# A change to a kernel

A Trainium2 kernel in raw Bass. Each change is traced through the code before it is run; then its result is given, and at the end why.

## The inputs

From the reference program:

~~~python
D_MODEL = 1024
BATCH = 1
SEQ = 256
DEPTH = 2
D_MIX = D_MODEL
HEAD_DIM = 64
A_HEADS = 6
A_DIM = A_HEADS * HEAD_DIM
IDX_HEADS = 4
IDX_DIM = 64
TOPK_MAX = 256
Q_BLOCK = 128
B_HEADS = 6
B_DK = 64
B_DV = 64
B_DIM = B_HEADS * B_DV
HGRN_CHUNK = 64
C_GROUPS = 4
C_DIM = D_MIX - A_DIM - B_DIM
C_GROUP_DIM = C_DIM // C_GROUPS
C_CHUNK = 128
ROPE_THETA = 10000.0
F_DENSE = 2816
N_EXPERTS = 8
TOP_K = 2
F_EXPERT = 3584
N_DENSE = (DEPTH + 1) // 2
N_MOE = DEPTH // 2
EPS = 1e-6
IN_WIDTHS = (A_DIM, HEAD_DIM, HEAD_DIM, IDX_HEADS * IDX_DIM, IDX_DIM, IDX_HEADS, B_HEADS * B_DK, B_HEADS * B_DK, B_HEADS * B_DV, B_HEADS * B_DV, 2 * C_DIM)
IN_DIM = sum(IN_WIDTHS)
N_HEADS = 16
HEAD_DIM_2 = D_MODEL // N_HEADS
HD = N_HEADS * HEAD_DIM_2
ROT_DIM = HEAD_DIM_2 // 4
ROPE_THETA_2 = 500000.0
N_KV_GROUPS = 2
HEADS_PER_GROUP = N_HEADS // N_KV_GROUPS
CMP_LEN = 32
CMP_STRIDE = 16
CMP_HIDDEN = 256
SLC_LEN = 64
SLC_TOPK = 16
WIN = 512
D_FF = 2816
CONV_W = 3
RMS_EPS = 1e-6
def setup_inputs(seed=0):
    out = dict(first_inputs(seed))
    for name, value in second_inputs(seed + 1).items():
        if name != "x":
            out[name + "_2"] = value
    return out
def setup_inputs(seed=0):
    import zlib
    import numpy as np
    out = dict(_drawn_inputs(seed))
    spreads = {}
    factors = {'hgrn_out_norm': 5.776,
     'gmlp_vnorm_g': 6.969,
     'gmlp_vnorm_b': 5.397,
     'gmlp_b_s': 8.0,
     'a_norm_2': 4.771,
     'a_b_f_2': 2.905,
     'a_q_gain_2': 8.0,
     'a_k_gain_2': 7.431,
     'kv_norm_2': 8.0,
     'kc_pe_2': 8.0,
     'vc_pe_2': 62.87,
     'kc_gain_2': 22.422,
     'ks_gain_2': 8.0,
     'kw_gain_2': 8.0,
     'b_norm_2': 8.0,
     'b_b_gate_2': 47.689,
     'b_q_gain_2': 8.0,
     'f_norm_2': 2.732,
     'f_conv_b_2': 5.722}
    for name, (base, spread) in spreads.items():
        noise = np.random.default_rng([zlib.crc32(name.encode()), seed]).standard_normal(out[name].shape)
        drawn = base * np.exp(spread * noise) if base else spread * noise
        out[name] = __import__('jax').numpy.asarray(drawn.astype(out[name].dtype))
    for name, factor in factors.items():
        out[name] = (out[name] * factor).astype(out[name].dtype)
    return out
~~~

## The kernel

This version passes the check below. Parts that the changes do not touch are left out, as marked.

~~~python
from contextlib import ExitStack, contextmanager
import numpy as np
import concourse.bass as bass
from concourse import mybir
F32 = mybir.dt.float32
F32R = mybir.dt.float32r
I32 = mybir.dt.int32
U32 = mybir.dt.uint32
ALU = mybir.AluOpType
ACT = mybir.ActivationFunctionType
AX = mybir.AxisListType
P = 128
D = 1024
KC = D // P
T = 256
TB = T // P
HD = 64
EPS = 1e-6
NEG = -1e30
GONE = -3e38
# ... lines 21 to 28 left out
HEADS2 = 16
FA_DIM = 3 * D + HEADS2
# ... lines 31 to 34 left out
FG = 512
# ... lines 36 to 40 left out
LEVELS = 7
# ... lines 42 to 49 left out
C_IOTA = C_INV2 + 8
C_E = C_IOTA + P
C_LM = C_E + (LEVELS + 2) * P
C_END = C_LM + LEVELS * P
# ... lines 54 to 87 left out
        for kind, nh, W, turn in parts:
# ... lines 89 to 105 left out
class Counts:
    def __init__(self, eng):
        self.eng, self.waited, self.signalled, self.turns = eng, {}, {}, []
# ... lines 109 to 113 left out
    def got(self, sem, k=1):
        self.waited[sem] = self.waited.get(sem, 0) + k
        return self._value(self.waited[sem], sem)
    def sent(self, sem, k=1):
        self.signalled[sem] = self.signalled.get(sem, 0) + k
        return self._value(self.signalled[sem], sem)
    @contextmanager
    def loop(self, n, rates):
        before = (dict(self.waited), dict(self.signalled))
# ... lines 123 to 131 left out
def build(nc, a, consts, out):
    with ExitStack() as ctx:
        def semaphore(name):
            return ctx.enter_context(nc.semaphore(name))
# ... lines 136 to 167 left out
        w_used = semaphore("w_used")
# ... lines 169 to 172 left out
        root_in = semaphore("root_in")
        root_out = semaphore("root_out")
# ... lines 175 to 179 left out
        att_trcopied = semaphore("att_trcopied")
# ... lines 181 to 195 left out
        lf_abs = semaphore("lf_abs")
        lf_exp = semaphore("lf_exp")
        lf_ln = semaphore("lf_ln")
# ... lines 199 to 222 left out
        lin_evac = semaphore("lin_evac")
# ... lines 224 to 233 left out
        heads_ready = semaphore("heads_ready")
# ... lines 235 to 243 left out
        spatial = semaphore("spatial")
        router_logits = semaphore("router_logits")
        router_rows = semaphore("router_rows")
# ... lines 247 to 252 stand in the diff
        kc_normed = semaphore("kc_normed")
        dve_step = semaphore("dve_step")
        stored = semaphore("stored")
# ... lines 256 to 272 left out
        with nc.sbuf_tensor("raw", [P, RAW, SLOT], F32) as raw:
# ... lines 274 to 278 left out
        with nc.sbuf_tensor("cond_wide", [P, KC, P], F32) as cond_wide, nc.sbuf_tensor("gate_sums", [P, D], F32) as gate_sums:
# ... lines 280 to 282 left out
        X = sb("X", [P, TB, D])
        Zf = sb("Z", [P, TB * FA_DIM])
        mix = sb("mix", [P, TB, D])
        const = sb("const", [P, C_END])
        small = sb("small", [P, 704])
        lp = sb("lp", [P, 576])
        arena = sb("arena", [P, 11520])
        ps = ctx.enter_context(nc.psum_tensor("ps", [P, 8, 512], F32))
        ident = const[:, C_ID:C_ID + P]
        ones = const[:, C_M01 + P:C_M01 + 2 * P]
        def zrows(width):
            return Zf[:, 0:TB * width].rearrange("p (b n) -> p b n", b=TB)
# ... lines 295 to 311 left out
        stat_a = sm(32)
        stat_b = sm(32)
# ... lines 314 to 337 left out
        fa_logf = sm(32, b=2)
        fa_c = sm(32, b=2)
# ... lines 340 to 356 left out
        ar.at = a1
        h_QK = ar(1536)
        h_W = ar(1536, i=2)
        ar.at = a1 + 6144
# ... lines 361 to 365 left out
        h_t3 = Cut(arena, 9472)(384, b=1)
        h_lb = Cut(arena, 10752)(768, b=2)
        h_O = Cut(arena, a1)(768, b=2)
        h_sq = Cut(arena, a1 + 768)(768, b=2)
        ar.at = a1 + 3072
# ... lines 371 to 374 left out
        ar.at = 0
# ... lines 376 to 379 left out
        b2 = ar.at
        attP2 = ar(1024)
        attT2 = ar(1024)
# ... lines 383 to 388 stand in the diff
        ar(1024)
        nqT = [ar(512), ar(512)]
        attP2c, attT2c = ar(1024), ar(1024)
        ar.at = b2
# ... lines 393 to 396 left out
        ar.at = b2
# ... lines 398 to 429 left out
        both = [("heads", 4, 66, None)] * 2
# ... lines 431 to 446 left out
        ar.at = a1
# ... lines 448 to 462 left out
        qg, kg = lp[:, 0:64], lp[:, 64:128]
        bf_b = lp[:, 128:144]
# ... lines 465 to 470 left out
        def linear_slots(w, n):
            got = []
            for f0 in range(0, n, FG):
                nf = min(FG, n - f0)
                nk = KC if nf <= FG // 2 else KC // 2
                got += [(nk, nf, rows(w, c, nk, f0, nf)) for c in range(0, KC, nk)]
            return got
        block = ctx.enter_context(nc.Block())
        def linears():
            s = {}
            for l in range(2):
                for half in range(2):
                    s[f"ada{l}{half}"] = linear_slots(a["w_ada"][l, :, half * 3 * D:(half + 1) * 3 * D], 3 * D)
                s[f"in{l}"] = linear_slots(a["w_in"][l], IN_DIM)
                s[f"out{l}"] = linear_slots(a["w_out"][l], D)
                s[f"own{l}"] = s[f"ada{l}0"][8:]
                s[f"ada{l}0"] = s[f"ada{l}0"][:8]
# ... lines 488 to 493 stand in the diff
                w = a[f"{n}c_w1_2"]
                s[f"{n}c"] = [(8, 256, rows(w, 0, 8, 0, 256)), (8, 256, rows(w, 8, 8, 0, 256))]
            s["nsa_in"] = linear_slots(a["b_w_in_2"][0], NSA_DIM)
            s["nsa_out"] = linear_slots(a["b_w_out_2"][0], D)
# ... lines 498 to 500 left out
        ORDER = ["ada00", "own0", "in0", "ada01", "out0", "gate0", "ffn0", "ada10", "own1", "in1", "ada11", "out1", "gate1", "over", "moe",
                 "fa_in", "fa_out", "conv0", "kv", "nsa_in", "kc", "vc", "nsa_out", "conv1"]
# ... lines 503 to 509 left out
        LEN, BASE = [], {}
# ... lines 511 to 525 left out
        def _(sp):
# ... lines 527 to 529 left out
            def load(src, nk, nf):
# ... lines 531 to 534 left out
                dst = raw[:, r, 0:nk * nf].rearrange("p (k f) -> p k f", k=nk)
                sp.dma_start(dst, src).then_inc(raw_full[r], 16)
# ... lines 537 to 591 left out
            sp.dma_start(out[0].rearrange("(b p) n -> p b n", p=P), X[:, :, :]).then_inc(stored, 16)
            sp.wait_ge(stored, 16)
        @block.gpsimd
        def _(pool):
            counts = Counts(pool)
            got, sent = counts.got, counts.sent
            def load(dst, src, sem, **how):
                pool.dma_start(dst, src, **how).then_inc(sem, 16)
# ... lines 600 to 665 left out
        def _(act):
# ... lines 667 to 681 left out
            def upto(k):
                while n[0] <= min(k, stop[0] - 1):
                    split()
            def linear(name):
                upto(BASE[name] + len(SL[name]) - 1 + HI - 1)
# ... lines 687 to 738 left out
            def square_sums(src):
                for b in range(TB):
                    act.wait_ge(x_ready, got(x_ready))
                    act.activation(H[:, b, :], src[:, b, :], ACT.Square, accum_out=sumsq[:, b:b + 1]).then_inc(sumsq_ready, 1)
            def root(x, times=1):
                for _ in range(times):
                    act.wait_ge(root_in, got(root_in))
                    act.activation(x, x, ACT.Sqrt).then_inc(root_out, 1)
# ... lines 747 to 750 left out
            def attend(at, bufs, Ts, places_of, heads=()):
                heads = iter(heads)
                def exps(i):
                    _, nh, W = at.parts[i]
                    s = at.nth[i]
                    act.wait_ge(att_centred, at.scored(i))
                    for h in range(nh):
                        x = bufs[s % 3][:, h * 256:h * 256 + W]
                        last = act.activation(x, x, ACT.Exp, bias=negmax[:, s % 4, h:h + 1],
                                              accum_out=rowsum[:, s % 4, h:h + 1])
                    last.then_inc(att_exp, 1)
                def copies(i):
                    kind, nh, W = at.parts[i]
                    s = at.nth[i]
                    found = ps[:, 6:8, :].rearrange("p k n -> p (k n)")
                    act.wait_ge(att_tr, at.all(i))
                    if kind == "heads":
                        dst, last_use = next(heads)
                        if last_use is not None:
                            act.wait_ge(att_scores, at.scored(last_use))
                        act.activation(dst[0:W, :], found[0:W, 0:nh * T], ACT.Copy).then_inc(att_trcopied, 1)
                        return
                    if s >= 2:
                        act.wait_ge(att_out, at.scored(i) - 2)
                    kw = min(W, P)
                    n_cols = nh * ((W + P - 1) // P) * P
                    act.activation(Ts[s % 2][0:kw, 0:n_cols], found[0:kw, 0:n_cols], ACT.Copy).then_inc(att_trcopied, 1)
                def out_high(i):
                    act.wait_ge(att_out, at.scored(i))
                    o = at.outs(i) - 1
                    hi, _ = places_of(i)
                    act.activation(hi, ps[:, 2 + o % 2, 0:at.parts[i][1] * HD].rearrange("p (k t) -> p k t", t=P),
                                   ACT.Copy).then_inc(att_high, 1)
                n = len(at.parts)
                for i in range(at.lead):
                    copies(i)
                for k in range(n + 5):
                    if 0 <= k - 1 < n and at.parts[k - 1][0] != "heads":
                        exps(k - 1)
                    if at.lead <= k - 3 < n:
                        copies(k - 3)
                    if k >= 5 and at.last[k - 5]:
                        out_high(k - 5)
            def copy_heads(dst, banks, rows_):
                act.wait_ge(heads_tr, got(heads_tr))
                for k, (bank, w) in enumerate(banks):
                    act.activation(dst[0:rows_, 512 * k:512 * k + w], ps[0:rows_, bank, 0:w], ACT.Copy).then_inc(heads_sb, 1)
# ... lines 798 to 831 left out
            def cond_columns():
                act.wait_ge(cond_ready, got(cond_ready))
                act.activation(xT_hi[:, 0:4, :].rearrange("p a (b m) -> p (a b) m", b=2),
                                         condT.unsqueeze(2).to_broadcast([P, KC, P]), ACT.Copy).then_inc(cond_hi, 1)
# ... lines 836 to 846 left out
            def whole_sums(l, groups):
                for g in groups:
                    act.wait_ge(w_used, whole_slot(l, 2 * g + 1) + 1)
                    dst = gate_sums[:, 512 * g - 2048:512 * g - 1536] if g >= 4 else arena[:, 512 * g:512 * g + 512]
                    act.activation(dst, ps[:, WHOLE_BANKS[g], :], ACT.Copy).then_inc(ada_sums, 1)
            def log_of_sigmoid(t):
                act.wait_ge(lf_abs, got(lf_abs))
                act.activation(t, t, ACT.Exp, scale=-1.0).then_inc(lf_exp, 1)
                act.wait_ge(lf_exp, sent(lf_exp))
                act.activation(t, t, ACT.Ln, bias=ones[:, 0:1]).then_inc(lf_ln, 1)
            for l in range(2):
# ... lines 858 to 877 left out
                act.activation(h_kk, z[:, :, BF:BF + BD], ACT.Sigmoid, scale=-1.0).then_inc(kk_ready, 1)
# ... lines 879 to 883 left out
                act.wait_ge(lin_evac, 10 + 12 * l)
# ... lines 885 to 890 left out
                for level in range(LEVELS + 1):
                    act.wait_ge(decay_sum, got(decay_sum))
                    if level >= 2:
                        act.wait_ge(level_prod, (LEVELS + 2) * l + level)
# ... lines 895 to 923 left out
                        act.wait_ge(w_hi_ready, split_by_now + MOE_SLOTS)
                    stop[0] = len(LEN)
                    experts(main_pass, BASE["moe"])
# ... lines 927 to 935 stand in the diff
            def conv_layer(name):
                act.wait_ge(conv_tr, got(conv_tr))
# ... lines 938 to 942 left out
            linear("kv")
            to_columns(bank=4)
            root(stat_a[:, 0:8])
# ... lines 946 to 957 left out
            act.activation(zn[:, :, D:NSA_DIM], zn[:, :, D:NSA_DIM], ACT.Sigmoid).then_inc(gates_sig, 1)
# ... lines 959 to 976 left out
        def _(pe):
# ... lines 978 to 990 left out
            def linear(name, blocks=TB, cond=False, between={}):
                f = gi = 0
                slots = SL[name]
                i = 0
                while i < len(slots):
                    nk, nf, _ = slots[i]
                    per = KC // nk
                    if gi >= 2:
                        pe.wait_ge(lin_evac, got(lin_evac))
                    for part in range(per):
                        hi, lo = slot(nk)
                        for k in range(nk):
                            c = part * nk + k
                            for b in range(blocks):
                                if cond:
                                    xh, xl = (x[:, c // 2, c % 2 * P:c % 2 * P + P] for x in (xT_hi, xT_lo))
                                else:
                                    xh, xl = (x[:, c, b * P:(b + 1) * P] for x in (xT_hi, xT_lo))
                                last = three(ps[:, 2 * (gi % 2) + b, 0:nf], xh, xl, hi[:, k, :], lo[:, k, :],
                                             c == 0, c == KC - 1)
                        last.then_inc(w_used, 1)
                    if gi in between:
                        between[gi]()
                    i += per
                    gi += 1
                got(lin_evac, min(2, gi))
# ... lines 1017 to 1033 left out
            def turns(n_, bank):
                for _ in range(n_):
                    pe.matmul(ps[:, bank, :], ident, const[:, 0:FG], start=True, stop=True)
            def to_columns(src, first=0, bank=0, blocks=True, beside=None):
                for b in range(TB):
                    if b == 0 or blocks:
                        pe.wait_ge(rows_ready, got(rows_ready))
                    for k in range(first // 2, 4):
                        for c in range(max(first, 2 * k), 2 * k + 2):
                            last = pe.transpose(ps[:, bank + k, (c % 2) * T + b * P:(c % 2) * T + (b + 1) * P],
                                                src[:, b, c * P:(c + 1) * P], ident)
                        if b == TB - 1:
                            last.then_inc(tr_psum, 1)
# ... lines 1047 to 1053 stand in the diff
                        pe.wait_ge(att_trcopied, at.all(i - 1))
                    if kind == "heads":
                        rows_of = ops[i]
                        for h in range(nh):
# ... lines 1058 to 1065 left out
                    for c in range(nch):
                        for h in range(nh):
                            u = (c * 2 + h % 2) * (nh // 2) + h // 2
# ... lines 1069 to 1072 left out
                def scores(i):
                    q, k, _, heads = ops[i]
                    _, nh, W = at.parts[i]
# ... lines 1076 to 1084 left out
                def sums(i):
                    v = ops[i][2]
                    _, nh, W = at.parts[i]
# ... lines 1088 to 1094 left out
                    n_v, shared = nh // 2, len(v) == 1
                    for parity in range(2):
                        out_ = ps[HD * parity:HD * parity + HD, 2 + o % 2, :]
                        for j in range(1 if shared else n_v):
                            w = n_v * P if shared else P
                            for c in range(nch):
                                x = ((c * 2 + parity) * n_v + j) * P
                                last = pe.matmul(out_[:, j * P:j * P + w], v[0 if shared else 2 * j + parity](c),
                                                 Ts[s % 2][0:kw, x:x + w], start=at.first[i] and c == 0,
                                                 stop=at.last[i] and c == nch - 1)
                    last.then_inc(att_out, 1)
# ... lines 1106 to 1111 stand in the diff
                    if k < n and at.parts[k][0] != "heads":
                        scores(k)
                    if 0 <= k - 4 < n and at.parts[k - 4][0] != "heads":
# ... lines 1115 to 1225 left out
            for l in range(2):
# ... lines 1227 to 1232 left out
                def head_columns():
                    pe.wait_ge(heads_ready, got(heads_ready))
# ... lines 1235 to 1239 left out
                linear(f"in{l}", between={0: lambda: pe.wait_ge(own_gate_taken, 2 * l + 2), 4: head_columns})
                pe.wait_ge(heads_sb, got(heads_sb, 4))
                for b in range(TB):
                    W = (b + 1) * P
# ... lines 1244 to 1248 left out
                pe.wait_ge(lin_evac, got(lin_evac, 0))
# ... lines 1250 to 1273 left out
                def products(level):
                    W = h_W[:, level % 2, :]
# ... lines 1276 to 1332 left out
                else:
# ... lines 1334 to 1344 left out
                    turns(3, 6)
                    tri = const[:, C_E + (LEVELS + 1) * P:C_E + (LEVELS + 2) * P]
                    pe.wait_ge(chosen_places, got(chosen_places))
                    pe.matmul(ps[:, 5, 0:8], tri, chosen[:, 0, :], start=True, stop=True)
                    pe.matmul(ps[:, 5, 8:16], ones, chosen[:, 0, :], start=True, stop=False)
                    pe.matmul(ps[:, 5, 8:16], tri, chosen[:, 1, :], start=False, stop=True)
                    pe.matmul(ps[:, 5, 16:24], ones, chosen[:, 0, :], start=True, stop=False)
                    pe.matmul(ps[:, 5, 16:24], ones, chosen[:, 1, :], start=False, stop=True).then_inc(places, 1)
                    turns(6, 6)
# ... lines 1354 to 1358 left out
                        pe.wait_ge(w_used, ROUTED)
                        pe.sem_inc(w_used, MOE_SLOTS)
                        pe.wait_ge(w_used, ROUTED + MOE_SLOTS)
# ... lines 1362 to 1375 stand in the diff
            def fa_blocks(hb, copied):
                qT, kT = qTb[hb % 2], kTb[hb % 2]
                return [(lambda h, b=b: qT[0:66, h * T + b * P:h * T + (b + 1) * P],
                         lambda h, b=b: kT[0:66, h * T:h * T + (b + 1) * P],
                         [lambda c, h=h: z[:, c, 2 * D + (4 * hb + h) * HD:2 * D + (4 * hb + h + 1) * HD]
# ... lines 1381 to 1387 stand in the diff
                for j in range(4):
                    last = pe.transpose(ps[:, 7, j * 44:(j + 1) * 44], conv_rows[0:44, j, :], ident[0:44, 0:44])
                last.then_inc(conv_tr, 1)
                pe.wait_ge(conv_sb, got(conv_sb))
                turns(4, 5)
# ... lines 1393 to 1395 left out
            turns(5, 2)
            to_columns(H)
            linear("kv")
# ... lines 1399 to 1408 left out
            def key_columns():
                pe.wait_ge(heads_ready, got(heads_ready))
# ... lines 1411 to 1435 left out
            pe.wait_ge(lin_evac, got(lin_evac, 0))
# ... lines 1437 to 1450 left out
            pe.wait_ge(heads_ready, got(heads_ready))
# ... lines 1452 to 1470 left out
        def _(dve):
# ... lines 1472 to 1475 left out
            def split():
# ... lines 1477 to 1481 left out
                dve.tensor_tensor(w_lo[:, k % RAW, 0:LEN[k]], raw[:, k % RAW, 0:LEN[k]],
                                  w_hi[:, k % HI, 0:LEN[k]].bitcast(F32), ALU.subtract).then_inc(w_lo_ready, 1)
                n[0] += 1
            def upto(k):
                while n[0] <= min(k, stop[0] - 1):
                    split()
            def step(ins):
                ins.then_inc(dve_step, 1)
                dve.wait_ge(dve_step, sent(dve_step))
            def tt(o, x, y, op):
                step(dve.tensor_tensor(o, x, y, op))
            def ts(o, x, s1, op0, s2=None, op1=None):
                if op1 is None:
                    step(dve.tensor_scalar(o, x, s1, None, op0))
                else:
                    step(dve.tensor_scalar(o, x, s1, s2, op0, op1))
# ... lines 1498 to 1505 stand in the diff
                    upto(BASE[name] + i + per - 1 + (ahead if i + per == len(slots) else 2))
                    dve.wait_ge(w_used, BASE[name] + i + per)
# ... lines 1508 to 1514 stand in the diff
                for k in range(first // 2, 4):
                    c = max(first, 2 * k)
                    dve.wait_ge(xT_hi_ready, got(xT_hi_ready))
                    dve.tensor_tensor(xT_lo[:, c:2 * k + 2, :],
                                      ps[:, bank + k, :].rearrange("p (k t) -> p k t", k=2)[:, c - 2 * k:2, :],
                                      xT_hi[:, c:2 * k + 2, :].bitcast(F32), ALU.subtract).then_inc(xT_ready, 1)
            def inv_root(o, x, width, overlapped=None):
                ts(o, x, 1.0 / width, ALU.mult, EPS, ALU.add)
                dve.reciprocal(o, o).then_inc(root_in, 1)
                dve.wait_ge(root_in, sent(root_in))
                if overlapped:
                    overlapped()
                dve.wait_ge(root_out, got(root_out))
            gains = [0]
            def inv_rms():
                dve.wait_ge(sumsq_ready, got(sumsq_ready, 2))
                inv_root(rstd, sumsq, D)
# ... lines 1532 to 1537 left out
            def norm_rows(adaptive):
                scale = mod[:, 1, :] if adaptive else gain
# ... lines 1540 to 1551 left out
            def gain_taken():
                beat().then_inc(gain_free, 1)
                dve.wait_ge(gain_free, sent(gain_free))
            def into_rows(z):
                def evac(gi, bank, f, nf):
                    step(dve.tensor_copy(z[:, 0, f:f + nf], ps[:, bank, 0:nf]))
                    dve.tensor_copy(z[:, 1, f:f + nf], ps[:, bank + 1, 0:nf]).then_inc(lin_evac, 1)
                    dve.wait_ge(lin_evac, sent(lin_evac))
                return evac
            def into_residual(gate):
                def evac(gi, bank, f, nf):
# ... lines 1563 to 1573 left out
                    beat().then_inc(lin_evac, 1)
                    dve.wait_ge(lin_evac, sent(lin_evac))
                return evac
            mods = [0]
            def condition():
                beat().then_inc(cond_ready, 1)
# ... lines 1580 to 1583 left out
                dve.tensor_tensor(xT_lo[:, 0:4, :].rearrange("p a (b m) -> p (a b) m", b=2), cb, xT_hi[:, 0:4, :].rearrange("p a (b m) -> p (a b) m", b=2).bitcast(F32), ALU.subtract).then_inc(cond_cols, 1)
                dve.wait_ge(cond_cols, sent(cond_cols))
            def ada(name):
                flat = arena[:, 0:3 * D]
                bias = flat if name == "ada00" else bias_late
                def evac(gi, bank, f, nf):
# ... lines 1590 to 1592 left out
                    dve.tensor_tensor(flat[:, f:f + nf], bias[:, f:f + nf], ps[:, bank, 0:nf], ALU.add).then_inc(lin_evac, 1)
                    dve.wait_ge(lin_evac, sent(lin_evac))
                def rows_in_memory():
                    dve.wait_ge(ld_x, 16)
                    beat().then_inc(x_ready, 2)
# ... lines 1598 to 1601 left out
                between = {2: inv_rms, 3: rows_of_norm}
# ... lines 1603 to 1614 left out
            def first_angles():
# ... lines 1616 to 1620 left out
                beat().then_inc(angles_ready, 1)
                dve.wait_ge(angles_ready, sent(angles_ready))
            def second_angles():
# ... lines 1624 to 1630 left out
                beat().then_inc(angles_ready, 1)
                dve.wait_ge(angles_ready, sent(angles_ready))
            def beat():
                return dve.tensor_copy(tick[:, 1:2], tick[:, 0:1])
# ... lines 1635 to 1657 left out
            def attend(at, bufs, places_of, ops):
                def maxima(i):
                    _, nh, W = at.parts[i]
                    mask = ops[i][0]
                    s = at.nth[i]
                    dve.wait_ge(att_scores, at.scored(i))
                    if s >= 3:
                        dve.wait_ge(att_tr, at.all(at.scored_part(s - 3)))
                    for h in range(nh):
                        dve.tensor_tensor_reduce(
                            out=bufs[s % 3][:, h * 256:h * 256 + W],
                            in0=ps[:, 4 * (1 - s % 2) + h % 2, (h // 2) * 256:(h // 2) * 256 + W], in1=mask,
                            scale=HD ** -0.5, scalar=GONE, op0=ALU.add, op1=ALU.max,
                            accum_out=rowmax[:, s % 4, h:h + 1]).then_inc(dve_step, 1)
                    dve.wait_ge(dve_step, sent(dve_step, nh))
                    dve.tensor_scalar(negmax[:, s % 4, 0:nh], rowmax[:, s % 4, 0:nh], -1.0, None,
                                      ALU.mult).then_inc(att_centred, 1)
                def scaled(i):
                    kind, nh, W = at.parts[i]
                    _, weight, kept = ops[i]
                    s = at.nth[i]
                    total, inverse = rowsum[:, s % 4, 0:nh], rinv[:, s % 4, 0:nh]
                    dve.wait_ge(att_exp, at.scored(i))
                    x = bufs[s % 3][:, 0:nh * 256].rearrange("p (h w) -> p h w", h=nh)[:, :, 0:W]
                    if kind == "few":
                        tt(x, x, kept.unsqueeze(1).to_broadcast([P, nh, W]), ALU.mult)
                        step(dve.tensor_reduce(total, x, AX.X, ALU.add))
                        ts(total, total, 1.0, ALU.max)
                    step(dve.reciprocal(inverse, total))
                    if weight is not None:
                        tt(inverse, inverse, weight, ALU.mult)
                    dve.tensor_tensor(x, x, inverse.unsqueeze(2).to_broadcast([P, nh, W]), ALU.mult).then_inc(att_scaled, 1)
                def out_low(i):
                    o = at.outs(i) - 1
                    hi, lo = places_of(i)
                    dve.wait_ge(att_high, at.outs(i))
                    dve.tensor_tensor(lo, ps[:, 2 + o % 2, 0:at.parts[i][1] * HD].rearrange("p (k t) -> p k t", t=P),
                                      hi.bitcast(F32), ALU.subtract).then_inc(att_taken, 1)
                n = len(at.parts)
                for k in range(n + 5):
                    if k < n and at.parts[k][0] != "heads":
                        maxima(k)
                    if 0 <= k - 1 < n and at.parts[k - 1][0] != "heads":
# ... lines 1701 to 1711 stand in the diff
                return dve.scalar_tensor_tensor(dst[:, 2:T], u[:, 0:T - 2], w[0], dst[:, 2:T], ALU.mult, ALU.add)
            def dense(name, conv):
                for g in range(N_GROUPS):
# ... lines 1715 to 1719 left out
                    if conv:
                        for m, dst in ((0, cgate), (1, cval)):
                            dve.wait_ge(w_used, k + m + 1)
                            for j in range(2):
                                c = m * 22 + 2 * g + j
                                w = [convT[:, t * 44 + c:t * 44 + c + 1] for t in range(4)]
                                last = taps(dst[:, h + j * T:h + (j + 1) * T],
# ... lines 1727 to 1742 left out
                    dve.tensor_tensor(aT_lo[:, h // T:h // T + 2, :], act_f[:, cols].rearrange("p (j t) -> p j t", j=2),
                                      aT_hi[:, h // T:h // T + 2, :].bitcast(F32), ALU.subtract).then_inc(act_ready, 1)
# ... lines 1745 to 1749 left out
            def experts(to, base):
# ... lines 1751 to 1755 left out
                def act_low():
                    dve.wait_ge(to.act_hi, got(to.act_hi))
                    dve.tensor_tensor(aT_lo[:, :, 0:P], ps[:, 2, :].rearrange("p (j t) -> p j t", j=NT),
                                      aT_hi[:, :, 0:P].bitcast(F32), ALU.subtract).then_inc(to.act_cols, 1)
# ... lines 1760 to 1762 left out
                def signal_picked():
                    beat().then_inc(to.picked, 1)
                    dve.wait_ge(to.picked, sent(to.picked))
                def gathered_low(e):
                    x0 = e % 2 * P
                    for k in range(2):
                        dve.wait_ge(to.xg_hi_ready, got(to.xg_hi_ready))
                        dve.tensor_tensor(xT_lo[:, 4 * k:4 * k + 4, x0:x0 + P],
                                          ps[:, 6 + k, :].rearrange("p (c t) -> p c t", c=4),
                                          xT_hi[:, 4 * k:4 * k + 4, x0:x0 + P].bitcast(F32),
                                          ALU.subtract).then_inc(to.xg_ready, 1)
# ... lines 1774 to 1811 left out
            def add_gated(of):
                for b in range(TB):
                    tt(acc[:, b, :].rearrange("p (k n) -> p k n", k=2), of(b),
# ... lines 1815 to 1828 stand in the diff
            lp_loads = 0
            for l in range(2):
                if l == 0:
                    condition()
                ada(f"ada{l}0")
                if l:
                    beat().then_inc(lb_free, 1)
                    dve.wait_ge(lb_free, sent(lb_free))
                z = zrows(IN_DIM)
                F = z[:, :, BF:BF + BD]
                def roped(b):
                    for c0, nh in ((AQ, 7), (IQ, 5)):
                        rope(z[:, b, c0:c0 + nh * HD].rearrange("p (h d) -> p h d", h=nh), nh, 32,
                             cos1[:, b, :], sin1[:, b, :], rope_t)
                def roped_first():
# ... lines 1844 to 1846 left out
                    if l:
# ... lines 1848 to 1851 left out
                        beat().then_inc(lb_diff, 1)
                        dve.wait_ge(lb_diff, sent(lb_diff))
                def heads_made():
# ... lines 1855 to 1857 left out
                    dve.tensor_scalar(iw_half, z[:, :, IW:IW + IDX_HEADS], IDX_HEADS ** -0.5, None, ALU.mult).then_inc(heads_ready, 1)
                    dve.wait_ge(heads_ready, sent(heads_ready))
# ... lines 1860 to 1863 left out
                def forget_begun():
                    if l:
                        dve.wait_ge(lb_ln, got(lb_ln))
                        tt(h_lb[:, 0, :], lb_rows[:, 1, :], h_t1[:, 0, :], ALU.subtract)
                        tt(h_lb[:, 1, :], lb_rows[:, 0, :], h_t1[:, 0, :], ALU.subtract)
                    dve.scalar_tensor_tensor(h_t1, F, -1.0, F, ALU.mult, ALU.max).then_inc(lf_abs, 1)
                    dve.wait_ge(lf_abs, sent(lf_abs))
                def forget_made():
                    dve.wait_ge(lf_ln, got(lf_ln))
                    stt(h_LF, F, 0.0, h_t1, ALU.min, ALU.subtract)
                    if l:
                        lb = h_lb[:, 0:1, :].to_broadcast([P, TB, BD])
                        lcomp = h_lb[:, 1:2, :].to_broadcast([P, TB, BD])
                        tt(h_LF, h_LF, lcomp, ALU.add)
                        tt(h_t2, h_LF, lb, ALU.subtract)
                        tt(h_LF, h_LF, lb, ALU.max)
                        dve.scalar_tensor_tensor(h_t1, h_t2, -1.0, h_t2, ALU.mult, ALU.max).then_inc(lf_abs, 1)
                        dve.wait_ge(lf_abs, sent(lf_abs))
# ... lines 1882 to 1886 left out
                if l:
                    dve.wait_ge(lf_ln, got(lf_ln))
# ... lines 1889 to 1891 left out
                beat().then_inc(rec_rows, 1)
                dve.wait_ge(rec_rows, sent(rec_rows))
                for b in range(TB):
                    W = (b + 1) * P
# ... lines 1896 to 1902 left out
                    if b == 0:
                        beat().then_inc(idx_taken, 1)
# ... lines 1905 to 1931 left out
                def place_level(level):
# ... lines 1933 to 1941 left out
                    for a_ in range(2):
                        dst = halves(h_A[:, 768 * a_:768 * a_ + 768], level)[1].rearrange("p (u n) m -> p u n m", u=6)
# ... lines 1944 to 1951 left out
                beat().then_inc(ws_free, 1)
# ... lines 1953 to 1966 left out
                dve.tensor_tensor(V, V, vn_b.unsqueeze(1).to_broadcast([P, TB, C_DIM]), ALU.add).then_inc(v_normed, 1)
                dve.wait_ge(v_normed, sent(v_normed))
                dve.wait_ge(ld_ws, 32 * (l + 1))
                dve.tensor_tensor(ws, ws, const[:, C_M01:C_M01 + P].unsqueeze(1).to_broadcast([P, 4, P]), ALU.mult).then_inc(ws_masked, 1)
# ... lines 1971 to 1974 left out
                beat().then_inc(bias_free, 1)
# ... lines 1976 to 1989 left out
                dve.tensor_tensor(mix[:, :, 2 * BD:D], g_t, z[:, :, CU:CU + C_DIM], ALU.mult).then_inc(rows_ready, 1)
                dve.wait_ge(rows_ready, sent(rows_ready))
                beat().then_inc(lp_free, 1)
                dve.wait_ge(lp_free, sent(lp_free))
                beat().then_inc(gain_free, 1)
# ... lines 1995 to 2013 left out
                dve.tensor_tensor(mod[:, 2, :], gate_sums[:, :], bias_late[:, 2 * D:3 * D], ALU.add).then_inc(bias_taken, 1)
# ... lines 2015 to 2017 left out
                else:
# ... lines 2019 to 2028 left out
                    dve.tensor_tensor(ew[:, :, 0], best[:, :, 1], best[:, :, 0], ALU.subtract).then_inc(gate_diff, 1)
# ... lines 2030 to 2036 left out
                    beat().then_inc(chosen_places, 1)
# ... lines 2038 to 2071 left out
            for b in range(TB):
                dve.scalar_tensor_tensor(X[:, b, :], X[:, b, :], rstd[:, b:b + 1], gain, ALU.mult,
                                         ALU.mult).then_inc(x_ready, 1)
                dve.wait_ge(x_ready, sent(x_ready))
            beat().then_inc(gain_free, 1)
            dve.wait_ge(gain_free, sent(gain_free))
# ... lines 2078 to 2108 stand in the diff
            attend(fa, fa_bufs, fa_places, rows_ + rows_ + fa_blocks(0) + rows_ + fa_blocks(1) + rows_ + fa_blocks(2) + fa_blocks(3))
            beat().then_inc(conv_free, 1)
            dve.wait_ge(conv_free, sent(conv_free))
            beat().then_inc(gain_free, 1)
            dve.wait_ge(gain_free, sent(gain_free))
            linear("fa_out", into_residual(False))
            def conv_layer(name):
# ... lines 2116 to 2119 left out
                for b in range(TB):
                    x = X[:, b, :].rearrange("p (k n) -> p k n", k=2)
# ... lines 2122 to 2124 left out
            beat().then_inc(cmp_free, 1)
# ... lines 2126 to 2150 left out
            beat().then_inc(dup_ready, 1)
# ... lines 2152 to 2160 left out
            for i, (x, g) in enumerate(zip(keys, (ksg, kwg))):
                scale = stat_a[:, 4 * i:4 * i + 4].rearrange("p (b h) -> p b h", b=TB)
# ... lines 2163 to 2167 left out
            beat().then_inc(heads_ready, 1)
            dve.wait_ge(heads_ready, sent(heads_ready))
            def blocks():
                dve.wait_ge(raw_sb, got(raw_sb, 4))
                for i in range(2):
                    for side in range(2):
                        part = slice(side * HD, (side + 1) * HD)
                        src = rawT[i][part, :].rearrange("p (g n l s) -> p s l g n", g=2, l=8, s=2)[:, side]
# ... lines 2176 to 2179 left out
                    beat().then_inc(blk_ready, 1)
                    dve.wait_ge(blk_ready, sent(blk_ready))
                for i in range(2):
                    dve.wait_ge(blk_hi, got(blk_hi))
                    dve.tensor_tensor(blk_hl[i][1], blk32[i].rearrange("p l n -> p (l n)"),
                                      blk_hl[i][0].bitcast(F32), ALU.subtract).then_inc(blk_lo, 1)
            linear("nsa_in", into_rows(zn), between={0: blocks})
            z = zn
            dve.tensor_tensor(z[:, :, D:NSA_DIM], z[:, :, D:NSA_DIM], bgate.unsqueeze(1).to_broadcast([P, TB, 3 * HEADS2]), ALU.add).then_inc(bgate_added, 1)
# ... lines 2189 to 2193 left out
            for b in range(TB):
                scale = stat_a[:, HEADS2 * b:HEADS2 * b + HEADS2]
# ... lines 2196 to 2213 left out
            beat().then_inc(kc_normed, 1)
            dve.wait_ge(kc_normed, sent(kc_normed))
            beat().then_inc(heads_ready, 1)
            dve.wait_ge(heads_ready, sent(heads_ready))
# ... lines 2218 to 2230 left out
            beat().then_inc(conv_free, 1)
            dve.wait_ge(conv_free, sent(conv_free))
            beat().then_inc(gain_free, 1)
# ... lines 2234 to 2236 left out
            beat().then_inc(result, 1)
# ... lines 2238 to 2259 left out
~~~

## The check

Each version is built for the chip and then run in the instruction-level simulator with its race detector on. The run must end, and the outputs must be finite and agree with the reference within bounds. A version can fail by a data race, a semaphore race, a deadlock, NaN or inf, wrong values, a read of memory that it has not written, or a refusal by the build. The simulator fills memory that was never written with NaN and refuses most reads of bytes that still belong to an earlier tile.

## Change 1, to the kernel above

~~~diff
--- before.py
+++ after.py
@@ -247,6 +247,7 @@
         router_sb = semaphore("router_sb")
         fa_logf_ready = semaphore("fa_logf_ready")
         fa_cumsum = semaphore("fa_cumsum")
+        head_squares = semaphore("head_squares")
         dup_ready = semaphore("dup_ready")
         blk_lo = semaphore("blk_lo")
         cmp_out = semaphore("cmp_out")
@@ -383,6 +384,7 @@
         qa, ka = ar(TB * HEADS2 * 66, b=2), ar(TB * HEADS2 * 66, b=2)
         attP2b, attT2b = ar(1024), ar(1024)
         fa_sq = ar(1024)
+        head_sq = arena[:, b2:b2 + 2048].rearrange("p (b n) -> p b n", b=2)
         qTb, kTb = ([Zf[:, b * FA_DIM + 1024 * i:b * FA_DIM + 1024 * (i + 1)] for i in range(2)] for b in range(2))
         ar.at = b2 + 2048
         attP2d = ar(1024)
@@ -488,6 +490,7 @@
                 s[f"gate{l}"] = s[f"ada{l}1"][10:]
                 s[f"ada{l}1"] = s[f"ada{l}1"][:10]
             s["fa_in"] = linear_slots(a["a_w_in_2"][0], FA_DIM)
+            s["fa_in"] = s["fa_in"][-1:] + s["fa_in"][:-1]
             s["fa_out"] = linear_slots(a["a_w_out_2"][0], D)
             s["kv"] = linear_slots(a["kv_w_2"], KV_DIM)
             for n in "kv":
@@ -927,9 +930,16 @@
             square_sums(X)
             root(rstd)
             norm()
+            upto(BASE["fa_in"] + 4)
+            log_of_sigmoid(stat_b)
+            for i in range(2):
+                upto(BASE["fa_in"] + 8 + 4 * i)
+                act.wait_ge(lin_evac, 24 + 3 + 2 * i)
+                x = zrows(FA_DIM)[:, :, i * D:(i + 1) * D]
+                act.activation(head_sq, x, ACT.Square).then_inc(head_squares, 1)
+                upto(BASE["fa_in"] + 10 + 2 * i)
+                root(stat_a)
             linear("fa_in")
-            log_of_sigmoid(stat_b)
-            root(stat_a[:, 0:16], 4)
             attend(fa, fa_bufs, fa_T, fa_places, [(qTb[0], None), (kTb[0], None), (qTb[1], None), (kTb[1], None), (qTb[0], 5), (kTb[0], 5),
                                        (qTb[1], 9), (kTb[1], 9)])
             linear("fa_out")
@@ -1047,7 +1057,7 @@
                 if beside:
                     beside()
                 pe.wait_ge(xT_ready, got(xT_ready, 4 - first // 2))
-            def attend(at, bufs, Ts, ops):
+            def attend(at, bufs, Ts, ops, rows_made=None):
                 def transposed(i):
                     kind, nh, W = at.parts[i]
                     if i:
@@ -1106,6 +1116,8 @@
                 n = len(at.parts)
                 for i in range(at.lead):
                     transposed(i)
+                if rows_made is not None:
+                    pe.wait_ge(lin_evac, rows_made)
                 for k in range(n + 4):
                     if at.lead <= k - 3 < n:
                         transposed(k - 3)
@@ -1362,14 +1374,14 @@
                     experts(main_pass)
             turns(18, 5)
             to_columns(H)
-            linear("fa_in")
             z = zrows(FA_DIM)
-            pe.wait_ge(fa_logf_ready, got(fa_logf_ready))
-            tri = const[:, C_E + (LEVELS + 1) * P:C_E + (LEVELS + 2) * P]
-            pe.matmul(ps[:, 0, 0:16], tri, fa_logf[:, 0, :], start=True, stop=True)
-            pe.matmul(ps[:, 0, 16:32], ones, fa_logf[:, 0, :], start=True, stop=False)
-            pe.matmul(ps[:, 0, 16:32], tri, fa_logf[:, 1, :], start=False, stop=True).then_inc(fa_cumsum, 1)
-            turns(24, 6)
+            def forget_sums():
+                pe.wait_ge(fa_logf_ready, got(fa_logf_ready))
+                tri = const[:, C_E + (LEVELS + 1) * P:C_E + (LEVELS + 2) * P]
+                pe.matmul(ps[:, 4, 0:16], tri, fa_logf[:, 0, :], start=True, stop=True)
+                pe.matmul(ps[:, 4, 16:32], ones, fa_logf[:, 0, :], start=True, stop=False)
+                pe.matmul(ps[:, 4, 16:32], tri, fa_logf[:, 1, :], start=False, stop=True).then_inc(fa_cumsum, 1)
+            linear("fa_in", between={2: forget_sums})
             pe.wait_ge(heads_ready, got(heads_ready))
             def fa_rows(hb):
                 return [lambda h, b, src=src: src[:, b, (4 * hb + h) * 66:(4 * hb + h + 1) * 66] for src in (qa, ka)]
@@ -1381,7 +1393,7 @@
                           for h in range(4)], copied)
                         for b in range(TB)]
             attend(fa, fa_bufs, fa_T, fa_rows(0) + fa_rows(1) + fa_blocks(0, 1) + fa_rows(2) + fa_blocks(1, 3) +
-                   fa_rows(3) + fa_blocks(2, 7) + fa_blocks(3, 11))
+                   fa_rows(3) + fa_blocks(2, 7) + fa_blocks(3, 11), got(lin_evac, 0))
             linear("fa_out")
             def conv_layer(l):
                 pe.wait_ge(ld_conv, 32 * (l + 1))
@@ -1498,8 +1510,9 @@
             def stt(o, x, s, y, op0, op1):
                 step(dve.scalar_tensor_tensor(o, x, s, y, op0, op1))
             def linear(name, evac, between={}, ahead=2):
-                f = gi = i = 0
+                gi = i = 0
                 slots = SL[name]
+                f = 3 * D if name == "fa_in" else 0
                 while i < len(slots):
                     nk, nf, _ = slots[i]
                     per = KC // nk
@@ -1508,7 +1521,7 @@
                     evac(gi, 2 * (gi % 2), f, nf)
                     if gi in between:
                         between[gi]()
-                    f += nf
+                    f = (f + nf) % FA_DIM if name == "fa_in" else f + nf
                     i += per
                     gi += 1
             def to_columns(first=0, bank=0):
@@ -1701,11 +1714,6 @@
                         scaled(k - 1)
                     if k >= 5 and at.last[k - 5]:
                         out_low(k - 5)
-            def log_sigmoid(o, x, t, second=None):
-                dve.scalar_tensor_tensor(t, x, -1.0, x, ALU.mult, ALU.max).then_inc(lf_abs, 1)
-                dve.wait_ge(lf_abs, sent(lf_abs))
-                dve.wait_ge(lf_ln, got(lf_ln))
-                stt(o, x, 0.0, t, ALU.min, ALU.subtract)
             def taps(dst, u, w):
                 ts(dst, u, w[2], ALU.mult, w[3], ALU.add)
                 stt(dst[:, 1:T], u[:, 0:T - 1], w[1], dst[:, 1:T], ALU.mult, ALU.add)
@@ -1815,14 +1823,6 @@
                        mod[:, 2, :].rearrange("p (k n) -> p k n", k=2), ALU.mult)
                     dve.tensor_tensor(X[:, b, :], X[:, b, :], acc[:, b, :], ALU.add).then_inc(x_ready, 1)
                     dve.wait_ge(x_ready, sent(x_ready))
-            def head_norm(dst, src, nh, g, rows_=P, sq=None):
-                x = src
-                t = sq[0:rows_, 0:nh * HD].rearrange("p (h d) -> p h d", h=nh)
-                tt(t, x, x, ALU.mult)
-                step(dve.tensor_reduce(stat_a[0:rows_, 0:nh], t, AX.X, ALU.add))
-                inv_root(stat_a[0:rows_, 0:nh], stat_a[0:rows_, 0:nh], HD)
-                tt(dst, x, stat_a[0:rows_, 0:nh].unsqueeze(2).to_broadcast([rows_, nh, HD]), ALU.mult)
-                tt(dst, dst, g[0:rows_, :].unsqueeze(1).to_broadcast([rows_, nh, HD]), ALU.mult)
             step(dve.memset(tick, 0.0))
             dve.wait_ge(cond_tr, got(cond_tr))
             step(dve.tensor_copy(condT, ps[:, 7, 0:KC]))
@@ -2078,31 +2078,50 @@
             lp_loads += 128
             dve.wait_ge(ld_lp, lp_loads)
             norm()
-            linear("fa_in", into_rows(zrows(FA_DIM)))
             z = zrows(FA_DIM)
-            tt(fa_logf, z[:, :, 3 * D:FA_DIM], bf_b.unsqueeze(1).to_broadcast([P, TB, HEADS2]), ALU.add)
             lf_t = stat_b.rearrange("p (b h) -> p b h", b=2)
-            log_sigmoid(fa_logf, fa_logf, lf_t)
-            beat().then_inc(fa_logf_ready, 1)
-            dve.wait_ge(fa_logf_ready, sent(fa_logf_ready))
-            for src0, dst, g in ((0, qa, qg), (D, ka, kg)):
+            def forget_begun():
+                tt(fa_logf, z[:, :, 3 * D:FA_DIM], bf_b.unsqueeze(1).to_broadcast([P, TB, HEADS2]), ALU.add)
+                dve.scalar_tensor_tensor(lf_t, fa_logf, -1.0, fa_logf, ALU.mult, ALU.max).then_inc(lf_abs, 1)
+                dve.wait_ge(lf_abs, sent(lf_abs))
+            def forget_made():
+                dve.wait_ge(lf_ln, got(lf_ln))
+                dve.scalar_tensor_tensor(fa_logf, fa_logf, 0.0, lf_t, ALU.min, ALU.subtract).then_inc(fa_logf_ready, 1)
+                dve.wait_ge(fa_logf_ready, sent(fa_logf_ready))
+            def forget_columns():
+                dve.wait_ge(fa_cumsum, got(fa_cumsum))
+                step(dve.tensor_copy(fa_c.rearrange("p b h -> p (b h)"), ps[:, 4, 0:32]))
+                up8 = float(HD) ** 0.5
+                for b in range(TB):
+                    q4 = qa[:, b, :].rearrange("p (h d) -> p h d", h=HEADS2)
+                    k4 = ka[:, b, :].rearrange("p (h d) -> p h d", h=HEADS2)
+                    c = fa_c[:, b, :].unsqueeze(2)
+                    step(dve.memset(q4[:, :, 64:65], up8))
+                    ts(q4[:, :, 65:66], c, up8, ALU.mult)
+                    ts(k4[:, :, 64:65], c, -1.0, ALU.mult)
+                    step(dve.memset(k4[:, :, 65:66], 1.0))
+            def head_sums():
+                dve.wait_ge(head_squares, got(head_squares))
+                step(dve.tensor_reduce(stat_a, head_sq.rearrange("p b (h d) -> p (b h) d", d=HD), AX.X, ALU.add))
+                ts(stat_a, stat_a, 1.0 / HD, ALU.mult, EPS, ALU.add)
+                dve.reciprocal(stat_a, stat_a).then_inc(root_in, 1)
+                dve.wait_ge(root_in, sent(root_in))
+            def heads_normed(src0, dst, g):
+                dve.wait_ge(root_out, got(root_out))
                 for b in range(TB):
                     x = z[:, b, src0:src0 + D].rearrange("p (h d) -> p h d", h=HEADS2)
                     o = dst[:, b, :].rearrange("p (h d) -> p h d", h=HEADS2)[:, :, 0:HD]
-                    head_norm(o, x, HEADS2, g, sq=fa_sq)
-            dve.wait_ge(fa_cumsum, got(fa_cumsum))
-            step(dve.tensor_copy(fa_c.rearrange("p b h -> p (b h)"), ps[:, 0, 0:32]))
-            up8 = float(HD) ** 0.5
-            for b in range(TB):
-                q4 = qa[:, b, :].rearrange("p (h d) -> p h d", h=HEADS2)
-                k4 = ka[:, b, :].rearrange("p (h d) -> p h d", h=HEADS2)
-                c = fa_c[:, b, :].unsqueeze(2)
-                step(dve.memset(q4[:, :, 64:65], up8))
-                ts(q4[:, :, 65:66], c, up8, ALU.mult)
-                ts(k4[:, :, 64:65], c, -1.0, ALU.mult)
-                step(dve.memset(k4[:, :, 65:66], 1.0))
-            beat().then_inc(heads_ready, 1)
-            dve.wait_ge(heads_ready, sent(heads_ready))
+                    scale = stat_a[:, HEADS2 * b:HEADS2 * (b + 1)]
+                    tt(o, x, scale.unsqueeze(2).to_broadcast([P, HEADS2, HD]), ALU.mult)
+                    tt(o, o, g.unsqueeze(1).to_broadcast([P, HEADS2, HD]), ALU.mult)
+            def keys_made():
+                head_sums()
+                heads_normed(D, ka, kg)
+                beat().then_inc(heads_ready, 1)
+                dve.wait_ge(heads_ready, sent(heads_ready))
+            linear("fa_in", into_rows(zrows(FA_DIM)),
+                   {0: forget_begun, 1: forget_made, 2: forget_columns, 3: head_sums,
+                    4: lambda: heads_normed(0, qa, qg), 5: keys_made})
             def fa_blocks(hb):
                 return [(const[:, C_NEG + AT[b]:C_NEG + AT[b] + (b + 1) * P], None, None) for b in range(TB)]
             rows_ = [None] * 2
~~~

### Trace

1. The hunks in order.
- Semaphore `head_squares` is added.
- `head_sq` is a view of `arena[:, b2:b2+2048]`.
- The last slot of `s["fa_in"]` moves to the front.
- ACT: log-of-sigmoid, two Squares and two roots are placed among the splits.
- PE `attend`: gains `rows_made`, a `lin_evac` wait after the leading transposes.
- PE `fa_in`: the cumulative sums move to bank 4, after group 2, and `turns(24, 6)` goes.
- DVE `linear`: `f` starts at 3072 and wraps.
- DVE: `log_sigmoid` and `head_norm` go. The forget, norm and heads work becomes six `between` entries.

2. Slot order. FA_DIM = 3*1024+16 = 3088. `linear_slots` gives six 512-wide groups of two slots (nk=4), then one slot (8, 16): 13 slots. Rotated, group 0 is slot 0 (16 columns), and groups 1..6 are slots 1-2, 3-4, ..., 11-12. On DVE `f` runs 3072, then (3072+16)%3088 = 0, 512, ..., 2560. Groups 1,2 hold q, 3,4 k, 5,6 v. PE computes `per = KC // nk` for each slot, so the short slot in front gives per=1 with c=0..7. The slot count is unchanged, so later BASE values stay.

3. Does `24 + 3 + 2 * i` match the evacuations? ada{l}0 keeps 8 slots (4 groups). IN_DIM = 2884 gives 6 groups and out gives 2, so 12 per layer. This fits the existing wait `10 + 12 * l`, and that wait at l=1 also implies that ffn0 adds none. The moe evacuations are in left-out lines; nothing printed adds to `lin_evac` there. Taking 24, value 27 means groups 0,1,2 are out (all of q), and 29 means groups 3,4 (all of k). Each increment rides on block 1's copy, and block 0's copy was waited on by `step`.

4. Can ACT block? HI is not printed, but DVE's `ahead=2` at a linear's last group needs slot +14, while ACT's `linear` gives +12+HI-1, so HI >= 3. Take HI=3, the tightest case, where split k needs slot k-3 used.
- First trips: ACT goes up to +4, which needs slot 1 used. DVE splits +2 before group 0, so PE can use slots 1,2. DVE evacuates group 0 and sends `lf_abs`. At group 1 it needs +4, already split, and `forget_made` receives `lf_ln`.
- ACT goes to +8, which needs slot 5 used (group 3). PE first runs `forget_sums`, which waits `fa_logf_ready` from DVE's group 1. Group 3 then waits evacuation 1. DVE's group 2 asks +6, so slots 5,6 have their low halves. No cycle appears.

5. Middle and last trips.
- DVE group 3 needs +8, split before ACT waits 27. `head_sums` waits the q Square, which needs only group 2.
- ACT then goes to +10, needing slot 7 used (group 4, after evacuation 2), then meets `root_in`. DVE group 4 needs +10, which is ready, and waits `root_out`.
- ACT goes to +12, needing slot 9 used (group 5, after evacuation 3), waits 29 and squares k. DVE group 5 needs +12, ready before 29 is waited on, and `keys_made` pairs the second square and root.
- Group 6 asks +14, which ACT reaches in `linear("fa_in")` after the second root, with slot 11 used.
Counts: two `root_in` against two `root_out`, two `head_squares` against two waits, one each of `lf_abs` and `lf_ln`.

6. Is `head_sq` overwritten while it is read? The second Square follows `root`, whose `root_in` comes from a reciprocal issued after `step(dve.tensor_reduce(...))` completed. `stat_a` is rewritten by the second `head_sums` only after `heads_normed(0, ...)`, whose every `tt` is stepped. ACT's second root waits for the second `root_in`.

7. Where does `head_sq` lie? `attP2` and `attT2` take b2..b2+2048, and `qa`, `ka` follow at b2+2048. So `head_sq` covers exactly the first attention pair and misses qa and ka. Attention writes there only after PE's scores or transposes, hence after `heads_ready`, which follows the last reduction. Both Squares write all 2048 columns before the reduce, so nothing unwritten is read. The reduce input is [P, 32, 64] and `stat_a` is [P, 32]; (b h) merges at stride 64.

8. `qa`, `ka` and `head_sq` are now written while PE still streams `xT_hi`/`xT_lo`. Do they share bytes? The declarations of xT and H are left out. H's transposes end before `xT_ready`, so H is safe. The size bound b2 + 9344 <= 11520 leaves at most 2176 columns below b2, too few for both xT halves (4096), but their place stays unprinted. This is the main residue.

9. Bank 4. PE `linear` uses banks 0..3, `to_columns(H)` 0..3 and `turns(18, 5)` bank 5. The three groups in bank 4 write disjoint columns: 0:16 is complete before the start at 16, and the second start clears bits, not data, as the Trainium skill's PSUM page states. The accumulation at 16:32 follows directly. DVE reads bank 4 after `fa_cumsum`, while PE is in banks 2,3. The first scores use banks 4,5 (s=0), after `heads_ready`, which follows that read. No collision.

10. `heads_ready` now precedes group 6. PE's leading transposes read qa and ka and write banks 6,7. ACT copies them into qTb/kTb at Zf offsets 0..2047 and 3088..5135, the old q and k rows. DVE has finished with those before `heads_ready`, and ACT's Squares precede its copies through `root_in`. Group 6 writes columns 2560..3071 of each block, which is disjoint. Its banks 0,1 are touched by scores s=1 only after `pe.wait_ge(lin_evac, rows_made)`. `got(lin_evac, 0)` is evaluated after `linear`, whose final `got(lin_evac, min(2, gi))` brings the count to 24+7=31. The same wait covers V. DVE's last evacuation needs only ACT's split +14, which comes before ACT's copies, so there is no deadlock.

11. Same-engine reads. `forget_begun` steps `fa_logf` and waits `lf_abs`. `forget_made` signals on the writing instruction, and PE and DVE both wait for it. In `forget_columns` every write is stepped. The gains `qg`, `kg`, `bf_b` are in `lp`, waited by `ld_lp` before `norm()`. `heads_normed` uses `z` during `linear`, before `z = zn`.

12. Removed functions: could left-out code still call `head_norm` or `log_sigmoid`? The layer loop computes its log inline. The printed kv and q sections form their own `scale` slices of `stat_a`. The lines before `kc_normed` are left out, so that is a small residue. Removing `turns(24, 6)` removes no wait.

13. Weighing: every printed wait has its producer, no cycle arises, and the values are the same arithmetic. The riskiest new access is ACT's Square into `head_sq`, reused for k; the reciprocal's `root_in` increment after the stepped reduce, with ACT's `root_in` wait, closes it. The remaining risk is the unseen placement of xT and the assumed 24. The forecast is a pass.

Verdict before the run: it passes the check (chance of passing: 81 in 100).

### Result

The version passed the check. It also gave the right result on a Trainium2 chip.

## Why change 1 passed

A near version failed with a data race:

~~~text
PsumBankConflict: PSUM bank conflict (core 0): PE WRITE(ps) and the earlier DVE READ(ps) both use PSUM bank 0, partitions 0-31, and nothing orders them: the earlier instruction is DVE instruction #1274 and engine PE is only synchronized with DVE instructions through #1271.
Prior Instruction I-27587 : DVE TensorCopy wait:S[w_used]>=798 out=[dt.float32@Z_set+2560:[[6176, 128], [1, 512]]] in=[dt.float32@ps_set:[[4096, 128], [1, 512]]]  update:S[dve_step]++1
[cut]
~~~

From that version to this one:

~~~diff
--- before.py
+++ after.py
@@ -1058,5 +1058,5 @@
                     beside()
                 pe.wait_ge(xT_ready, got(xT_ready, 4 - first // 2))
-            def attend(at, bufs, Ts, ops):
+            def attend(at, bufs, Ts, ops, rows_made=None):
                 def transposed(i):
                     kind, nh, W = at.parts[i]
@@ -1117,4 +1117,6 @@
                 for i in range(at.lead):
                     transposed(i)
+                if rows_made is not None:
+                    pe.wait_ge(lin_evac, rows_made)
                 for k in range(n + 4):
                     if at.lead <= k - 3 < n:
@@ -1392,5 +1394,5 @@
                         for b in range(TB)]
             attend(fa, fa_bufs, fa_T, fa_rows(0) + fa_rows(1) + fa_blocks(0, 1) + fa_rows(2) + fa_blocks(1, 3) +
-                   fa_rows(3) + fa_blocks(2, 7) + fa_blocks(3, 11))
+                   fa_rows(3) + fa_blocks(2, 7) + fa_blocks(3, 11), got(lin_evac, 0))
             linear("fa_out")
             def conv_layer(l):
~~~

The version holds because `pe.wait_ge(lin_evac, rows_made)` replaces an order that the change removed. `keys_made` is the `between` entry of group 5, so DVE signals `heads_ready` before it evacuates group 6. That last group holds v columns 2560 to 3071 in banks 0 and 1. PE's leading transposes may start at `heads_ready`, since they use banks 6 and 7. DVE's `4 * (1 - s % 2) + h % 2` puts the scores of s=0 in banks 4 and 5, and those of s=1 in banks 0 and 1.

The near version lacks the wait. Its message names a DVE TensorCopy to `Z_set+2560` that reads `ps` bank 0, which is group 6, block 0. PE was ordered only through #1271 and the copy is #1274. The PE write is likely the scores of s=1.

Here `got(lin_evac, 0)` is evaluated after PE's `linear`, which has counted seven groups. The wait therefore needs the seventh evacuation. That increment rides on block 1's copy, issued after block 0's stepped copy, so it covers both bank reads and the v rows. In the kernel before the change `heads_ready` came after the whole of `linear`. The deciding rule, no unordered accesses by two engines to one bank and quadrant, stands in the message and in the Trainium skill's PSUM page.

The trace in hindsight. Step 10 decided it: it found group 6 still in banks 0,1 after `heads_ready` and named the wait that closes it. The near run confirms that hazard. One detail of step 9 is false: `forget_sums` issues three matmuls but opens two accumulation groups, columns 0:16 and 16:32, and the last two matmuls share columns 16:32. Its conclusion stands, since the groups run one after the other. Recounted: 13 slots, 7 groups, 24+7=31, and Square waits of 27 and 29. Step 3 took the starting 24 as given, since the moe evacuations are left out. Steps 8 and 12 left open where xT lies and whether unseen code calls the removed functions; step 4 inferred HI >= 3. The pass settles, for the simulator, the absence of a race, of a missing name and of a deadlock. Step 13 ranked the reuse of `head_sq` as riskiest, but the near run shows that the bank handover of step 10 deserved that place.

To carry over. When a ready signal is moved ahead of a linear's last group, list which PSUM banks and rows that group still owns, and check that the consumer waits for its evacuation before its first write to those banks.
